# First FFN's RMS norm moved onto the transposed row blocks, with the rotary tables and weight rounding rescheduled

A Trainium2 kernel in Tile, reviewed for correctness before it was run.

## The reference

~~~python
import math
import jax, jax.numpy as jnp
from jax import lax
import numpy as np
D_MODEL = 1024
BATCH = 1
SEQ = 512
DEPTH = 1
PLE_DIM = 256
D_FF = 2816
C_CONV = D_MODEL
CONV_WIDTH = 31
HEAD_DIM = 128
HEADS_PER_GROUP = 4
GROUPS = ((128, 1), (512, 4), (2048, 16))
N_GROUPS = len(GROUPS)
N_HEADS = HEADS_PER_GROUP * N_GROUPS
ATTN_W = N_HEADS * HEAD_DIM
ATTN_OUT_W = HEADS_PER_GROUP * HEAD_DIM
Q_BLOCK = 128
ROPE_THETA = 10000.0
EPS = 1e-6
NEG = -1e30
IN_SPLITS = (2 * C_CONV, ATTN_W, ATTN_W, ATTN_W, 2 * D_MODEL)
IN_W = sum(IN_SPLITS)
kernel_name = "hybrid_gated_conv_dilated_attn_block"
def rms_norm(x, g):
    xf = x.astype(jnp.float32)
    y = xf * lax.rsqrt(jnp.mean(xf * xf, axis=-1, keepdims=True) + EPS)
    return (y * g.astype(jnp.float32)).astype(x.dtype)
def layer_norm(x, g, b):
    xf = x.astype(jnp.float32)
    mu = jnp.mean(xf, axis=-1, keepdims=True)
    var = jnp.mean(jnp.square(xf - mu), axis=-1, keepdims=True)
    y = (xf - mu) * lax.rsqrt(var + EPS)
    return (y * g.astype(jnp.float32) + b.astype(jnp.float32)).astype(x.dtype)
def swiglu(x, w_gate, w_up, w_down):
    return (jax.nn.silu(x @ w_gate) * (x @ w_up)) @ w_down
def rotary(t, cos, sin):
    t1, t2 = jnp.split(t, 2, axis=-1)
    return jnp.concatenate([t1 * cos - t2 * sin, t2 * cos + t1 * sin], axis=-1).astype(t.dtype)
def dilated_window_attention(q, k, v, dilation, steps):
    b, s, h, hd = q.shape
    L = s // dilation
    nb = -(-L // Q_BLOCK)
    Lp = nb * Q_BLOCK
    def to_strided(t):
        t = t.reshape(b, L, dilation, h, hd).transpose(0, 2, 3, 1, 4)
        t = jnp.pad(t, ((0, 0), (0, 0), (0, 0), (0, Lp - L), (0, 0)))
        return t.reshape(b, dilation, h, nb, Q_BLOCK, hd)
    def with_prev(t):
        prev = jnp.concatenate([jnp.zeros_like(t[:, :, :, :1]), t[:, :, :, :-1]], axis=3)
        return jnp.concatenate([prev, t], axis=4)
    qb = to_strided(q)
    kw = with_prev(to_strided(k))
    vw = with_prev(to_strided(v))
    scores = jnp.einsum('bdhnqc,bdhnkc->bdhnqk', qb, kw).astype(jnp.float32) * (hd ** -0.5)
    qi = jnp.arange(Q_BLOCK)[:, None]
    ki = jnp.arange(2 * Q_BLOCK)[None, :]
    dist = qi + Q_BLOCK - ki
    k_abs = jnp.arange(nb)[:, None, None] * Q_BLOCK - Q_BLOCK + ki[None]
    valid = (dist >= 0)[None] & (dist <= steps)[None] & (k_abs >= 0)
    scores = jnp.where(valid, scores, NEG)
    m = jnp.max(scores, axis=-1, keepdims=True)
    e = jnp.exp(scores - m)
    den = jnp.sum(e, axis=-1)
    o = jnp.einsum('bdhnqk,bdhnkc->bdhnqc', e, vw.astype(jnp.float32)) / den[..., None]
    lse = m[..., 0] + jnp.log(den)
    o = o.reshape(b, dilation, h, Lp, hd)[:, :, :, :L].transpose(0, 3, 1, 2, 4).reshape(b, s, h, hd)
    lse = lse.reshape(b, dilation, h, Lp)[..., :L].transpose(0, 3, 1, 2).reshape(b, s, h)
    return o.astype(q.dtype), lse
def conformer_conv(a_glu, w_dw, b_dw, g_ln, b_ln, w_out):
    a, gate = jnp.split(a_glu, 2, axis=-1)
    a = a * jax.nn.sigmoid(gate)
    a = lax.conv_general_dilated(
        a, w_dw[:, None, :].astype(a.dtype), window_strides=(1,),
        padding=[(CONV_WIDTH - 1, 0)],
        dimension_numbers=('NWC', 'WIO', 'NWC'),
        feature_group_count=C_CONV) + b_dw
    a = jax.nn.silu(layer_norm(a, g_ln, b_ln))
    return a @ w_out
def setup_inputs(seed: int = 0) -> dict:
    key = jax.random.key(seed)
    ks = iter(jax.random.split(key, 32))
    f32 = jnp.float32
    def w(shape, fan_in, scale=1.0):
        return jax.random.normal(next(ks), shape, f32) * (scale * fan_in ** -0.5)
    def gain(shape):
        return 1.0 + 0.02 * jax.random.normal(next(ks), shape, f32)
    def bias(shape):
        return 0.02 * jax.random.normal(next(ks), shape, f32)
    x = jax.random.normal(next(ks), (BATCH, SEQ, D_MODEL), f32)
    p = jax.random.normal(next(ks), (DEPTH, BATCH, SEQ, PLE_DIM), f32)
    positions = jnp.broadcast_to(jnp.arange(SEQ, dtype=jnp.int32)[None], (BATCH, SEQ))
    L = DEPTH
    return {
        "x": x, "p": p, "positions": positions,
        "g_ffn1": gain((L, D_MODEL)),
        "w_ffn1_gate": w((L, D_MODEL, D_FF), D_MODEL),
        "w_ffn1_up": w((L, D_MODEL, D_FF), D_MODEL),
        "w_ffn1_down": w((L, D_FF, D_MODEL), D_FF),
        "g_mix": gain((L, D_MODEL)),
        "w_in": w((L, D_MODEL, IN_W), D_MODEL),
        "w_dw": w((L, CONV_WIDTH, C_CONV), CONV_WIDTH),
        "b_dw": bias((L, C_CONV)),
        "g_conv_ln": gain((L, C_CONV)),
        "b_conv_ln": bias((L, C_CONV)),
        "w_conv_out": w((L, C_CONV, D_MODEL), C_CONV),
        "w_attn_out": w((L, ATTN_OUT_W, D_MODEL), ATTN_OUT_W),
        "w_mix_out": w((L, D_MODEL, D_MODEL), D_MODEL),
        "g_ffn2": gain((L, D_MODEL)),
        "w_ffn2_gate": w((L, D_MODEL, D_FF), D_MODEL),
        "w_ffn2_up": w((L, D_MODEL, D_FF), D_MODEL),
        "w_ffn2_down": w((L, D_FF, D_MODEL), D_FF),
        "g_ple": gain((L, D_MODEL)),
        "w_ple_gate": w((L, D_MODEL, D_MODEL), D_MODEL),
        "w_ple_proj": w((L, PLE_DIM, D_MODEL), PLE_DIM),
        "g_final": gain((D_MODEL,)),
    }
def reference(x, p, positions, g_ffn1, w_ffn1_gate, w_ffn1_up, w_ffn1_down, g_mix, w_in,
              w_dw, b_dw, g_conv_ln, b_conv_ln, w_conv_out, w_attn_out, w_mix_out,
              g_ffn2, w_ffn2_gate, w_ffn2_up, w_ffn2_down, g_ple, w_ple_gate, w_ple_proj,
              g_final):
    b, s, _ = x.shape
    inv_freq = ROPE_THETA ** (-jnp.arange(0, HEAD_DIM, 2, dtype=jnp.float32) / HEAD_DIM)
    ang = positions.astype(jnp.float32)[..., None] * inv_freq
    cos = jnp.cos(ang)[:, :, None, :].astype(x.dtype)
    sin = jnp.sin(ang)[:, :, None, :].astype(x.dtype)
    split_pts = list(np.cumsum(IN_SPLITS)[:-1])
    h = x
    for i in range(DEPTH):
        h = h + 0.5 * swiglu(rms_norm(h, g_ffn1[i]), w_ffn1_gate[i], w_ffn1_up[i], w_ffn1_down[i])
        u = rms_norm(h, g_mix[i])
        z = u @ w_in[i]
        a_glu, q, k, v, gate_logits = jnp.split(z, split_pts, axis=-1)
        y_conv = conformer_conv(a_glu, w_dw[i], b_dw[i], g_conv_ln[i], b_conv_ln[i], w_conv_out[i])
        q = rotary(q.reshape(b, s, N_HEADS, HEAD_DIM), cos, sin)
        k = rotary(k.reshape(b, s, N_HEADS, HEAD_DIM), cos, sin)
        v = v.reshape(b, s, N_HEADS, HEAD_DIM)
        outs, lses = [], []
        for gi, (window, dilation) in enumerate(GROUPS):
            hs = slice(gi * HEADS_PER_GROUP, (gi + 1) * HEADS_PER_GROUP)
            o_g, lse_g = dilated_window_attention(q[:, :, hs], k[:, :, hs], v[:, :, hs],
                                                  dilation, window // dilation)
            outs.append(o_g)
            lses.append(lse_g)
        alpha = jax.nn.softmax(jnp.stack(lses, axis=0), axis=0)
        o = jnp.sum(alpha[..., None].astype(q.dtype) * jnp.stack(outs, axis=0), axis=0)
        y_attn = o.reshape(b, s, ATTN_OUT_W) @ w_attn_out[i]
        g_a, g_b = jnp.split(jax.nn.sigmoid(gate_logits), 2, axis=-1)
        h = h + (g_a * y_conv + g_b * y_attn) @ w_mix_out[i]
        h = h + 0.5 * swiglu(rms_norm(h, g_ffn2[i]), w_ffn2_gate[i], w_ffn2_up[i], w_ffn2_down[i])
        gate = jax.nn.sigmoid(rms_norm(h, g_ple[i]) @ w_ple_gate[i])
        h = h + gate * (p[i] @ w_ple_proj[i])
    return rms_norm(h, g_final)
_drawn_inputs = setup_inputs
def setup_inputs(seed=0):
    import zlib
    import numpy as np
    out = dict(_drawn_inputs(seed))
    spreads = {}
    factors = {'g_ffn1': 6.951,
     'g_mix': 7.745,
     'b_dw': 39.76,
     'g_conv_ln': 190.581,
     'b_conv_ln': 184.285,
     'g_ffn2': 29.745,
     'g_ple': 200.0,
     'g_final': 22.633,
     'w_ple_gate': 17.519,
     'p': 3.375,
     'w_ple_proj': 3.372}
    for name, (base, spread) in spreads.items():
        noise = np.random.default_rng([zlib.crc32(name.encode()), seed]).standard_normal(out[name].shape)
        drawn = base * np.exp(spread * noise) if base else spread * noise
        out[name] = __import__('jax').numpy.asarray(drawn.astype(out[name].dtype))
    for name, factor in factors.items():
        out[name] = (out[name] * factor).astype(out[name].dtype)
    return out
~~~

## The kernel before

This version passed the check below.

Parts that the change does not touch are left out, as marked.

~~~python
import math
from contextlib import ExitStack
import numpy as np
import concourse.bass as bass
import concourse.tile as tile
from concourse import mybir
from concourse._compat import with_exitstack
F32 = mybir.dt.float32
F32R = mybir.dt.float32r
I32 = mybir.dt.int32
AF = mybir.ActivationFunctionType
OP = mybir.AluOpType
AX = mybir.AxisListType
PSUM = bass.MemoryType.PSUM
P = 128
S = 512
D = 1024
DF = 2816
KD = D // P
KF = DF // P
NB = S // P
HD = 128
NSLOT = 4
NG = 3
TAPS = 31
EPS = 1e-6
NEG = -1e30
ISQ = HD ** -0.5
DILATIONS = (1, 4, 16)
V_G1, V_GM, V_G2, V_GP, V_GF, V_BDW, V_GLN, V_BLN = (8 * i for i in range(8))
V_DW = 64
C_M = (0, 256, 768, 1280)
MAGIC = float(0x5F3759DF)
NT = 61
SLAB = 1024
NW = 16
RAW = 4
AHEAD = 2
N_NORM = {"1": ((1, 2), (1, 7)), "2": ((0, 6), (1, 3))}
FINAL = ("B21", "T3", "B22", "T4")
HOLD = 4
LEAD = {"T4": 5, "B11": 3, "B21": 3}
NEXT = 3
EARLIER = 4
FIRST = True
MORE = 1
SUMS = 2
A11, A12, A21, A22 = range(4)
PRODUCTS = ("B11", "B21", "T2", "T1", "T3", "B22", "T4")
MIXED = ("B11", "T1", "T2", "B22", "T3", "B21", "T4")
EARLY = 1
ROUNDS = ((0, 1), (1, 2), (3, 2), (5, 2), (7, 2), (9, 2))
PLAN = (("gu", 1), ("gu", 2), ("gu", 3), ("dn", 1), ("gu", 4), ("gu", 5), ("dn", 2), ("gu", 6), ("gu", 7), ("dn", 3),
        ("gu", 8), ("gu", 9), ("dn", 4), ("gu", 10), ("dp", 0), ("dn", 5))
HELD = (3, 5, 7)
BY_ = False
N_FORM = 10
N_LAST = 3
AFTER_M = {"B11": 2, "T1": 2, "T2": 2, "B22": 2, "T3": 2, "B21": 2, "T4": 2}
TABLES = {"T3": 1, "B22": 1}
TABLES_P = 1
TABLES_D = {"B21": 1, "T3": 1, "B22": 1}
QUOTA = {"T4": 2, "B11": 3, "B21": 2, "T2": 1, "T1": 3, "T3": 3, "B22": 3}
POOL_MIX = False
POOL_SUMS = False
POOLED = ("win", "v", "ao", "co")
RAISED = ("dp", "v0")
BY_DMA = ("B11", "B21", "T4")
N_GLU = (0, 0) + (6,) * 14
N_QK = ((2, 0, 1),) * 6
N_V0, N_V = 4, 1
N_TURN = 6
N_SOON = 2
N_GATE = 6
N_WARM = 10
# ... lines 76 to 83 left out
TWO_PI = _pieces()
ROUND = 12582912.0
# ... lines 86 to 89 left out
def ffn_order(n):
    out = [("gq", n, j, q) for j in range(EARLY) for q in range(4)]
    for step in PLAN:
        if step[0] == "dp":
            out += [("dp", n, step[1], x_) for x_ in range(2)]
        else:
            out += [(n, step, q) for q in PRODUCTS]
# ... lines 97 to 117 left out
def block_kernel(ctx: ExitStack, tc: tile.TileContext, a, out):
    nc = tc.nc
    V, A, PE, G = nc.vector, nc.scalar, nc.tensor, nc.gpsimd
    const = ctx.enter_context(tc.tile_pool(name="const", bufs=1))
    act = ctx.enter_context(tc.tile_pool(name="act", bufs=1))
    wts = ctx.enter_context(tc.tile_pool(name="wts", bufs=1))
    small = ctx.enter_context(tc.tile_pool(name="small", bufs=1))
    psum = ctx.enter_context(tc.tile_pool(name="psum", bufs=1, space=PSUM))
    dram = ctx.enter_context(tc.tile_pool(name="dram", bufs=1, space=bass.MemoryType.DRAM))
# ... lines 127 to 131 left out
    def T(n, dt=F32, w=S):
        return act.tile([P, w], dt, name=name(n), tag="t", bufs=NT)
    def by_class(t):
        return t.rearrange("p (i c) -> p c i", c=NB)
    def classes(t):
# ... lines 137 to 141 left out
    def bank(n="ps", tag="ps"):
        return psum.tile([P, S], F32, name=name(n), tag=tag, bufs=6 if tag == "ps" else 2)
    def tiny(n, w):
        return small.tile([P, w], F32, name=name(n), tag=f"tiny{w}", bufs=10)
# ... lines 146 to 148 left out
    def quarter(n, step, q):
# ... lines 150 to 155 left out
        return rows("w_ffn%s_down" % n, x_, 2 * ROUNDS[step[1]][0] + 2 * y)
    def rows(what, x_, k):
        src = a[what][4 * x_:4 * x_ + 4, :, k * P:(k + 2) * P].rearrange("m p i -> p m i")
        return [(slice(0, 4), slice(0, 2 * P), src)]
    def source(key):
# ... lines 161 to 169 left out
    def sources(key):
# ... lines 171 to 173 left out
        if key[0] == "v":
            return [(slice(2 * i, 2 * i + 2), slice(0, 2 * HD), blocks_of(a["w_v"][key[1], 2 * key[2] + i], 2)[:, :, HD:])
                    for i in range(2)]
        if key[0] == "gq":
            return quarter(key[1], ("gu", key[2]), key[3])
        if key[0] == "dp":
            return rows("w_ffn%s_down" % key[1], key[3], 2 * ROUNDS[key[2]][0])
        src = source(key)
        if len(src.shape) == 3:
            return [(slice(0, src.shape[1]), slice(0, src.shape[2]), src)]
        return [(None, slice(0, src.shape[-1]), src)]
    def blocks_of(t, k):
        return t.rearrange("p (k c) -> p k c", k=k)
    def places(t, srcs):
        for ks, cs, src in srcs:
            yield t[:, cs] if ks is None else blocks_of(t, SLAB // cols(srcs))[:, ks, cs], src
    def cols(srcs):
        return max(c.stop for _, c, _ in srcs)
    def by_dma(key):
        return product(key) in BY_DMA or key[0] in POOLED + RAISED or key[0] == "gq" and key[2] > 0
    def product(key):
        return key[2] if key[0] in ("1", "2", "m") else None
    def W(n, dt=F32):
        return wts.tile([P, SLAB], dt, name=name(n), tag="w", bufs=NW)
    def fetch(srcs, first_=False, hold=False):
        r = W("wh", F32R) if first_ else W("wr")
        if hold:
            V.memset(r[:, 0:1].bitcast(F32), 0.0)
        for to, src in places(r, srcs):
            (G if first_ else nc.sync).dma_start(to, src)
        return r if srcs[0][0] is not None else r[:, :cols(srcs)]
    def row_of(srcs):
        at, out = 0, []
# ... lines 207 to 211 left out
    def load_one(hold=False):
        i = state["load"]
        key = order[i]
        q = product(key)
        if key[0] == "gq" or q is None:
            raws[i] = fetch(sources(key), first_=key[0] in POOLED or key[0] == "gq" and by_dma(key), hold=hold)
        elif q == "B11":
            for z in (A21, A22, A11):
                quarters[key[:2], z] = fetch(quarter(key[0], key[1], z))
        elif q == (MIXED if key[0] == "m" else PRODUCTS)[1]:
            quarters[key[:2], A12] = fetch(quarter(key[0], key[1], A12))
        state["load"] = i + 1
    def sum_one():
        i = state["sum"]
        state["sum"] = i + 1
        q = product(order[i])
        if q is None:
            return
        def z(k, pop=False):
# ... lines 231 to 234 left out
        E = G if POOL_SUMS and k[1][0] == "dn" or POOL_MIX and k[0] == "m" else V
# ... lines 236 to 344 left out
    def ahead(what, one, to):
        while state[what] < min(to, len(order)):
            one()
    def soon_(i, to):
        while state["early"] < min(to + 1, len(order)):
            j = state["early"]
# ... lines 351 to 354 left out
    def slab(key):
# ... lines 356 to 370 left out
        return halves.pop(i)
    def mm3(ps, wh, wl, xh, xl, start, stop, part=False):
        PE.matmul(ps, wh, xh, start=start, stop=False, skip_group_check=part)
        PE.matmul(ps, wh, xl, start=False, stop=False, skip_group_check=part)
        PE.matmul(ps, wl, xh, start=False, stop=stop, skip_group_check=part)
    def unit(ps, key, xs, ks=range(KD), beside={}):
        h, l = slab(key)
        for k in ks:
# ... lines 379 to 381 left out
            mm3(ps, h[:, c], l[:, c], xs[k][0], xs[k][1], k == ks[0], k == ks[-1])
    def split(src, n, scale=None, w=S):
        h, l = T(n + "h", F32R), T(n + "l", F32R)
        hh, ll = h[:, :w], l[:, :w]
        if scale is None:
            A.activation(hh, src, AF.Copy)
            V.tensor_sub(ll, src, hh.bitcast(F32))
        else:
            A.activation(hh, src, AF.Copy, scale=scale)
            V.scalar_tensor_tensor(ll, src, scale, hh.bitcast(F32), op0=OP.mult, op1=OP.subtract)
        return hh, ll
    def scaled(src, n, scale, by=lambda t: t):
        u, h, l = T("u"), T(n + "h", F32R), T(n + "l", F32R)
        A.activation(by(u), src, AF.Copy, scale=scale)
        V.tensor_copy(h, u)
        V.tensor_sub(l, u, h.bitcast(F32))
        return u, (h, l)
    gx = const.tile([P, V_DW + KD * S], F32, name="gx")
    gains, res = gx[:, :V_DW], gx[:, V_DW:]
    taps = const.tile([P, KD * TAPS], F32, name="taps")
    ident = const.tile([P, P], F32, name="ident")
    freq = const.tile([P, 1], F32, name="freq")
    one = const.tile([P, P], F32, name="one")
    mean = const.tile([P, P], F32, name="mean")
    one_r = const.tile([P, P], F32R, name="one_r")
    warm = const.tile([P, 1], F32, name="warm")
    V.memset(one, 1.0)
    V.memset(mean, 1.0 / D)
    V.tensor_copy(one_r, one)
    A.activation(warm, mean[:, 0:1], AF.Silu)
    p = bank("warm")
    for _ in range(N_WARM):
        PE.matmul(p[:, :P], one, one, start=True, stop=True)
    p = None
    def gain(v, c):
        return gains[:, v + c:v + c + 1]
    def begin(norm):
        rs_ = [W("wr") for _ in range(2)]
        hl = [(W("wh", F32R), W("wl", F32R)) for _ in rs_]
        x = [res[:, :S] if c == 0 else T("x") for c in range(KD)]
        xs, us = [], {}
        cuts = [[(0, slice(0, 256)), (0, slice(512, 768))], [(0, slice(256, 512)), (0, slice(768, 1024))],
                [(1, slice(0, 512)), (1, slice(512, 1024))]]
        def piece(j, queue):
            for i, c in cuts[j]:
                g, at = divmod(c.start, S)
                src = quarter("1", ("gu", 0), (A11, A12)[i])[g][2]
                queue.dma_start(rs_[i][:, c], src[:, at:at + c.stop - c.start])
        def part(j):
# ... lines 431 to 445 left out
        for c in range(KD):
            us[c], z = scaled(by_class(x[c]), "xs", gain(V_G1, c), classes)
            xs.append(z)
            if c < 3:
                part(c)
            if c == HOLD:
                load_one(True)
            if c == KD - 1:
                split_one()
        for c in range(KD):
            norm.add(x[c])
        halves[0], halves[1] = hl
        return x, xs, us
    def rsqrt(m, y, t):
        V.tensor_scalar(t.bitcast(I32), m.bitcast(I32), 1, None, op0=OP.logical_shift_right)
        V.tensor_scalar(y.bitcast(I32), t.bitcast(I32), -1.0, MAGIC, op0=OP.mult, op1=OP.add)
        for _ in range(3):
            V.tensor_mul(t, m, y)
            V.scalar_tensor_tensor(t, t, -0.5, y, op0=OP.mult, op1=OP.mult)
            V.scalar_tensor_tensor(y, t, 1.5, y, op0=OP.add, op1=OP.mult)
    class Norm:
        def __init__(self):
            self.acc = self.last = None
        def add(self, t):
            sq = T("sq")
            A.activation(sq, t, AF.Square)
            self.flush()
            self.last = sq
        def flush(self):
            if self.acc is None:
                self.acc, self.last = self.last, None
            elif self.last is not None:
                V.tensor_add(self.acc, self.acc, self.last)
                self.last = None
        def total(self, m, by=None):
            every = [self.acc]
            if self.last is not None:
                every.append(self.last)
                self.last = None
            p = bank("ss")
            for b in range(NB):
                for i, t in enumerate(every):
                    PE.matmul(p[:, b:b + 1], by_class(t)[:, b] if by else t[:, b * P:(b + 1) * P], mean[:, 0:1], start=i == 0,
                              stop=i == len(every) - 1)
            V.tensor_scalar(m, p[:, :NB], EPS, None, op0=OP.add)
        def by_token(self, diag=True, *by):
            m, y, t = (small.tile([P, NB], F32, name=name(q), tag="nt" + q, bufs=2) for q in "myt")
            self.total(m, *by)
            rsqrt(m, y, t)
            if diag:
                yh, yl = (small.tile([P, NB], F32R, name=name(q), tag="nt" + q, bufs=2) for q in ("yh", "yl"))
                V.tensor_copy(yh, y)
                V.tensor_sub(yl, y, yh.bitcast(F32))
                self.diag = T("diag", F32R), T("diag", F32R)
                for d, z in zip(self.diag, (yh, yl)):
                    for b in range(NB):
                        V.tensor_scalar(d[:, b * P:(b + 1) * P], ident, z.bitcast(F32)[:, b:b + 1], None, op0=OP.mult)
            return y
        def spread(self):
            p = bank("R")
            PE.matmul(p, one_r, self.diag[0], start=True, stop=False)
            PE.matmul(p, one_r, self.diag[1], start=False, stop=True)
            self.diag = None
            return p
        def on_all(self):
            p, R = self.spread(), T("R")
            A.activation(R, p, AF.Copy)
            return R
    class Rows(Norm):
        def __init__(self):
            super().__init__()
            self.cols = tiny("rows", 2 * NB)
        def add(self, b, x_):
            A.activation(T("sq"), h[b][:, x_ * S:(x_ + 1) * S], AF.Square, scale=D ** -0.5,
                         accum_out=self.cols[:, x_ * NB + b:x_ * NB + b + 1])
        def total(self, m):
            V.scalar_tensor_tensor(m, self.cols[:, :NB], EPS, self.cols[:, NB:], op0=OP.add, op1=OP.add)
    jobs, later = [], []
    def job(f, a_=0.0, v=0.0, queue=jobs):
        queue.append((f, a_, v))
    def next_job(queue=None):
        f, a_, v = (queue or jobs or later).pop(0)
        if queue is not later:
            spend(a_, v)
        f()
    def work(t):
        while jobs and all(x_ + y <= t or not y for x_, y in zip(spent, jobs[0][1:])):
            next_job()
        spent[:] = [max(x_ - t, 0.0) for x_ in spent]
    lo, hi = slice(0, 256), slice(256, 512)
    def form_pair(x1, x2, parts_, tile_=None, first_of=None, by=V):
        second, t = [], {"tile": tile_} if first_of is None else first_of
        def sub(o, half, p_, q_):
            def f():
                if o not in t:
                    t[o] = T("t")
                by.tensor_sub(t[o][:, half], p_(), q_())
            job(f, queue=later)
        def put(names, src):
            w, at = 256 * len(names), []
            def first_():
                if w == 256:
# ... lines 548 to 595 left out
    def quarters_of(p, q, h, l, xs_):
# ... lines 597 to 602 left out
        for i, (o, c, th, tl) in enumerate(at):
            PE.matmul(o, l[:, c], th, start=False, stop=i >= len(at) - 2, skip_group_check=True)
    def rows_of(ps, q, h_, l_, xs_, beside=None):
        h_, l_ = (z.rearrange("p (m k i) -> p k m i", m=4, k=len(xs_)) for z in (h_, l_))
        at = [(ps[g], slice(g * P, (g + 1) * P), k, *x_) for k, x_ in enumerate(xs_) for g in range(2)]
# ... lines 608 to 612 left out
        for o, c, k, th, tl in at:
            PE.matmul(o, th[:, c], l_[:, k], start=False, stop=k == len(xs_) - 1, skip_group_check=True)
    def add(q, ps, factor=None):
        x_, half = GOES[q]
        for i, p in enumerate(ps):
# ... lines 618 to 631 left out
    BANKS = {"B11": "pa", "B21": "pe", "T2": "pa", "T1": "pd", "T3": "pa", "B22": "pd", "T4": "pa"}
    GOES = {"B11": (0, 0), "B21": (0, 0), "T2": (0, 1), "T1": (1, 1), "T3": (1, 1), "B22": (0, 1), "T4": (1, 0)}
    h = [res[:, b * D:(b + 1) * D] for b in range(NB)]
    def ffn(n, xs, u, norm, out_, soon_=None, last_=None):
# ... lines 636 to 654 left out
        def plain(us_, beside):
            ps = bank("pg"), bank("pu")
            for k in range(KD):
# ... lines 658 to 661 left out
                for g, p in ((0, ps[0]), (4, ps[1])):
                    c = slice((g + k % 4) * P, (g + k % 4 + 1) * P)
                    mm3(p, h[:, c], l[:, c], xs[k][0], xs[k][1], k == 0, k == KD - 1)
            return ps
        def gated(pgs, pus):
            tg, tu = [T("tg") for _ in pgs], [T("tu") for _ in pus]
            for t, p in zip(tg, pgs):
                job(lambda t=t, p=p: V.tensor_mul(t, p, R[0]), v=0.69)
                job(lambda t=t: A.activation(t, t, AF.Silu), 0.63)
            for t, p, g in zip(tu, pus, tg):
                job(lambda t=t, p=p, g=g: V.tensor_mul(t, p, g), v=0.69)
            early.append(tu)
        def forms():
            second, parts_ = [], []
            def put(c, names, src):
# ... lines 677 to 682 left out
                second.append(lambda: job(end, v=0.69))
            def flush(n):
                while len(second) > n:
                    second.pop(0)()
            def sub(o, p_, q_):
                job(lambda: V.tensor_sub(o, p_, q_), v=0.43)
            for c in range(4):
                for q, (k, half) in {"B11": (c, lo), "B21": (c + 4, lo), "B22": (c + 4, hi)}.items():
                    xn[c][q] = tuple(z[:, half] for z in xs[k])
            t12s = [T("t") for _ in range(4)]
            for c, t12 in enumerate(t12s):
                x1, x2 = u[c], u[c + 4]
                sub(t12[:, lo], x1[:, hi], x1[:, lo])
                sub(t12[:, hi], x2[:, hi], t12[:, lo])
                put(c, ("T1", "T2"), t12)
                flush(2)
            def others():
                for c, t12 in enumerate(t12s):
                    x1, x2 = u.pop(c), u.pop(c + 4)
                    t34 = T("t")
                    sub(t34[:, lo], x2[:, hi], x1[:, hi])
                    sub(t34[:, hi], x2[:, lo], t12[:, hi])
                    put(c, ("T3", "T4"), t34)
                    flush(2)
                flush(0)
            return others
        R, half_r = [], []
        spent[:] = 0.0, 0.0
        def token():
            y = norm.by_token(True, *([True] if n == "1" else []))
            t = tiny("half", NB)
            V.tensor_scalar(t, y, 0.5, None, op0=OP.mult)
            half_r.append(t)
        done = []
        for half in range(2):
            us_ = [lambda i=i: slab(("gq", n, 0, 2 * half + i)) for i in range(2)]
            fs = {k: f for (at, k), f in zip(N_NORM[n], (token, lambda: R.append(norm.on_all()))) if at == half}
            if soon_ and half == 0:
                fs[2] = soon_
            done.append(plain(us_, fs))
            if half == (n == "1"):
                others = forms()
            if n == "2":
                work(10.9)
        if n == "1":
            gated(*done)
            others()
            work(10.9)
        else:
            others()
            gated(*done)
            work(10.9)
        done = others = None
        def both_halves(half):
            return bass.AP(tensor=R[0].tensor, offset=R[0].offset + half.start, ap=[R[0].ap[0], [0, 2], [1, 256]])
        def gate_up(j):
            ps = {q: bank(q) for q in ("pa", "pe", "pd")}
            t = {}
            us_ = W("u")
            if waiting:
                form()
            both = us_.rearrange("p (c s) -> p c s", s=S)
            for q in PRODUCTS:
                wh, wl = slab((n, ("gu", j), q))
                p = ps[BANKS[q]]
                while any(q not in z for z in xn):
                    next_job()
                quarters_of(p, q, wh, wl, [z[q] for z in xn])
                if q in ("B11", "T2", "T1"):
                    t[q] = T("p")
                    A.activation(t[q], p, AF.Copy)
                    spend(0.63)
                elif q == "T4":
                    while "done" not in t:
                        next_job()
                    V.tensor_mul(both[:, :, lo], p.rearrange("p (c s) -> p c s", s=256),
                                 t["gate"].rearrange("p (c s) -> p c s", s=256))
                    spend(0, 0.69)
                    keep(j, [both[:, i] for i in range(2)], us_)
                    if j not in HELD:
                        form()
                else:
                    z = t[{"B21": "B11", "T3": "T1", "B22": "T2"}[q]]
                    V.tensor_add(z, z, p)
                    spend(0, 0.69)
                    if q != "T3":
                        zs = z.rearrange("p (c s) -> p c s", s=256)
                        r_ = both_halves(lo if q == "B21" else hi)
                        job(lambda zs=zs, r_=r_: V.tensor_mul(zs, zs, r_), 0, 0.69)
                    if q == "B21":
                        job(lambda z=z: (A.activation(z, z, AF.Silu), t.update(gate=z)), 0.63)
                    elif q == "B22":
                        job(lambda z=z: A.activation(z, z, AF.Silu), 0.63)
                        job(lambda: t.update(done=V.tensor_mul(
                            both[:, :, hi], t["T1"].rearrange("p (c s) -> p c s", s=256),
                            t["T2"].rearrange("p (c s) -> p c s", s=256))), 0, 0.69)
                work(2.88)
                for _ in range(min(QUOTA.get(q, 0), len(later))):
                    next_job(later)
                background(TABLES.get(q, 0))
                if turns:
                    turns.pop(0)()
        ending = []
        def down(r):
            at, k_ = ROUNDS[r]
            ps = banks()
            last = r == len(ROUNDS) - 1
            for q in PRODUCTS:
                wh, wl = slab((n, ("dn", r), q))
                for k in range(k_):
                    while q not in pairs.get(at + k, ()):
                        next_job(later)
                p = ps[BANKS[q]]
                rows_of(p, q, wh, wl, [pairs[at + k].pop(q) for k in range(k_)], last_[0] if last and q == "T4" else None)
                add(q, p, half_r[0])
                if last and q == "T4":
                    last_[1]()
                for f in ending:
                    f()
                ending[:] = [lambda q=q: finish(out_, q)] if last and q in FINAL else []
                if not last:
                    background(TABLES_D.get(q, 0))
                work(k_ * 1.3)
        def down_plain(r):
            at, k_ = (2 * z for z in ROUNDS[r])
            for x_ in range(2):
                wh, wl = (z.rearrange("p (m k i) -> p k m i", m=4, k=k_) for z in slab(("dp", n, r, x_)))
                for two in ((0, 1), (2, 3)):
                    while any(at + i not in hid for i in range(k_)):
                        next_job(later)
                    each = [(bank("pd"), b, slice(b * P, (b + 1) * P)) for b in two]
                    for p, b, c in each:
                        for i in range(k_):
                            PE.matmul(p, hid[at + i][0][:, c], wh[:, i], start=i == 0, stop=False)
                            PE.matmul(p, hid[at + i][1][:, c], wh[:, i], start=False, stop=False)
                    for p, b, c in each:
                        for i in range(k_):
                            PE.matmul(p, hid[at + i][0][:, c], wl[:, i], start=False, stop=i == k_ - 1)
                    for p, b, c in each:
                        t = h[b][:, x_ * S:(x_ + 1) * S]
                        V.scalar_tensor_tensor(t, p, half_r[0][:, b:b + 1], t, op0=OP.mult, op1=OP.add)
                    spend(0, 1.5)
                    for _ in range(min(6, len(later))):
                        next_job(later)
                    background(2 * TABLES_P)
                    work(2 * k_ * 0.68)
            hid.clear()
        for key in PLAN:
            if key[0] == "gu":
                if key[1] == KF // 2 - 1:
                    keep(0, early[0])
                    early[0] = None
                if n == "1" and key[1] == 2:
                    tables()
                gate_up(key[1])
                if key[1] == KF // 2 - 1:
                    xn.clear()
                    xs.clear()
            elif key[0] == "dp":
                while waiting:
                    form()
                down_plain(key[1])
            else:
                down(key[1])
        work(999)
        return ending
    def finish(norm, q):
        if q in FINAL:
            x_, half = GOES[q]
            for i in range(2):
                norm.add(2 * half + i, x_)
    bg = []
    def background(n):
        for _ in range(min(n, len(bg))):
            bg.pop(0)()
    tabs = {}
    def tables():
        ip = act.tile([P, S], I32, name="ipos", tag="t", bufs=NT)
# ... lines 861 to 865 left out
        def do(f, *p, **q):
            bg.append(lambda: f(*p, **q))
        def less(t, k, w):
            do(V.scalar_tensor_tensor, t, k, -w, t, op0=OP.mult, op1=OP.add)
        def reduce(t):
            do(V.tensor_scalar, n, t, 1.0 / (2.0 * math.pi), ROUND, op0=OP.mult, op1=OP.add)
            do(V.tensor_scalar, n, n, -ROUND, None, op0=OP.add)
            for w in c[:3]:
                less(t, n, w)
        do(V.tensor_copy, classes(ang), by_class(ip))
        do(V.tensor_scalar, ang, ang, freq, None, op0=OP.mult)
        do(V.tensor_scalar, ip, ang, 1.0 / (2.0 * math.pi), None, op0=OP.mult)
# ... lines 878 to 890 left out
        reduce(ang)
        do(V.tensor_scalar, ang, ang, 3.1415925, -3.1415925, op0=OP.min, op1=OP.max)
        def end():
            A.activation(sin, ang, AF.Sin)
            V.scalar_tensor_tensor(n, ang, -1.0, ang, op0=OP.mult, op1=OP.max)
            V.tensor_scalar(n, n, -1.0, math.pi / 2, op0=OP.mult, op1=OP.add)
            A.activation(cos, n, AF.Sin)
            V.tensor_scalar(sin[0:64], sin[0:64], -1.0, None, op0=OP.mult)
        bg.append(end)
    norm = Norm()
    x, xs, u1 = begin(norm)
    norm.flush()
    def row_block(b, j):
        p = bank("tp", "cv")
        for i in range(KD // 2):
            PE.transpose(p[:, i * P:(i + 1) * P], by_class(x[4 * j + i])[:, b], ident)
        A.activation(h[b][:, j * S:(j + 1) * S], p, AF.Copy)
    def over(xs, v, ks, us_=None):
        for k in ks:
            if us_ is None:
                xs[k] = split(flipped(k), "xs", gain(v, k))
            else:
                us_[k], xs[k] = scaled(flipped(k), "xs", gain(v, k))
    turns = [lambda b=b, j=j: row_block(b, j) for j in (1, 0) for b in reversed(range(NB))]
    low, mid, high = range(2), range(2, KD // 2), range(KD // 2, KD)
    us, unorm = [None] * KD, Rows()
    ending = ffn("1", xs, u1, norm, unorm, None, [lambda: over(us, V_GM, low), lambda: over(us, V_GM, mid)])
    x.clear()
    background(len(bg))
    mask = T("mask")
    for at, w, c in ((2 * P, P, P), (3 * P, P, C_M[2] - P)):
        nc.sync.dma_start(mask[:, at:at + w], a["cst"][:, c:c + w])
    window = T("window")[:, :2 * P]
    for c in range(NB):
        nc.sync.dma_start(window[c * P // NB:(c + 1) * P // NB, :],
                          a["cst"].rearrange("(i c) k -> c i k", c=NB)[c][:, C_M[0]:C_M[0] + 2 * P])
    bg.append(lambda: V.tensor_copy(mask[:, :2 * P].rearrange("p (z c i) -> p z c i", z=2, c=NB),
                                    window.rearrange("p (z i c) -> p z c i", z=2, c=NB)))
    conv = {}
    summed = []
    def conv_start(cs, glus):
        accs = []
        for c, g in zip(cs, glus):
            acc = psum.tile([P, S], F32, name=name("acc"), tag="cv", bufs=2)
            accs.append(acc)
            w = taps[:, c * TAPS + 30:c * TAPS + 31]
            bg.append(lambda acc=acc, g=g, w=w, c=c: V.tensor_scalar(
                acc, g, w, gain(V_BDW, c), op0=OP.mult, op1=OP.add))
        for s in range(1, TAPS):
            if s == 3 and cs[0]:
                bg.append(lambda: sum_up((cs[0] - 2, cs[0] - 1)))
            for c, g, acc in zip(cs, glus, accs):
                w = taps[:, c * TAPS + 30 - s:c * TAPS + 31 - s]
                bg.append(lambda acc=acc, g=g, w=w, s=s: V.scalar_tensor_tensor(
                    acc[:, s:], g[:, :S - s], w, acc[:, s:], op0=OP.mult, op1=OP.add))
        def end(c, acc):
            t = T("cv")
            A.activation(classes(t), by_class(acc), AF.Copy)
            conv[c] = t
        for c, acc in zip(cs, accs):
            bg.append(lambda c=c, acc=acc: end(c, acc))
        if cs[1] == KD - 1:
            bg.append(lambda: sum_up(cs))
    def sum_up(cs):
        if not summed:
# ... lines 956 to 962 left out
    def glu(c, p1, p2, tg, g_, halves_=(0, 1)):
        if 0 in halves_:
            V.tensor_mul(tg, p1, R[0])
            A.activation(tg, tg, AF.Sigmoid)
            background(N_GLU[2 * c])
        if 1 in halves_:
            V.tensor_mul(p2, p2, R[0])
            V.tensor_mul(by_class(g_), classes(p2), classes(tg))
            background(N_GLU[2 * c + 1])
            glus.append(g_)
    for c in range(KD):
        z = c, bank("pb"), bank("pa"), T("gg"), T("glu")
        if c == 0:
            ws = [slab(("win", m)) for m in (8, 0)]
            for k in range(KD):
# ... lines 978 to 980 left out
                i = slice(k * P, (k + 1) * P)
                for p, (wh, wl) in zip(z[1:3], ws):
                    mm3(p, wh[:, i], wl[:, i], *us[k], k == 0, k == KD - 1)
            rcols.append(unorm.by_token())
            ws = wh = wl = p = None
            late = z
        else:
            unit(z[1], ("win", 8 + c), us, range(KD), {KD - 1: lambda: R.append(unorm.on_all())} if c == 1 else {})
            if late:
                glu(*late)
                late = None
            glu(*z, (0,))
            unit(z[2], ("win", c), us)
            glu(*z, (1,))
        if c == 1:
            rc, rs = tabs["cos"], tabs["sin"]
            V.tensor_mul(rc, rc, R[0])
            V.tensor_mul(rs, rs, R[0])
        if c % 2:
            conv_start((c - 1, c), glus)
            glus = []
    R, rcls = R[0], rcols[0]
    z = None
    def exchange(what, w, by_blk, by_cls):
        for i, (src, dst) in enumerate((by_blk, by_cls)):
            if src is None:
                continue
            t = dram.tile([S, w], F32, name=name(what))
# ... lines 1009 to 1012 left out
            for c in range(NB):
# ... lines 1014 to 1016 left out
                else:
                    nc.sync.dma_start(blk[c], src[z])
            if not i:
                nc.sync.dma_start(dst, cls)
    soon = []
    between = []
    def some(n):
        for _ in range(min(n, len(soon))):
            soon.pop(0)()
    def rotary(p, n, extra, blk, dma, fill=(lambda: None,) * 2):
        sw, t = T("sw"), T("rot")
        V.tensor_mul(t, p, rc)
        A.activation(sw[0:64], p[64:128], AF.Copy)
        A.activation(sw[64:128], p[0:64], AF.Copy)
        some(N_SOON)
        fill[0]()
        while between:
            between.pop(0)()
        background(extra[0])
# ... lines 1036 to 1057 left out
    class Attention:
# ... lines 1059 to 1084 left out
        def scores(self, xs):
            return {i + 4: lambda x=x: self.score((x, x + 1)) for i, x in enumerate(xs) if i % 2 == 0}
        def last(self):
            return self.scores(range(NB, 2 * NB))
        def soft(self, xs):
# ... lines 1090 to 1102 left out
        def weigh(self, part):
# ... lines 1104 to 1113 left out
            else:
# ... lines 1115 to 1118 left out
                V.tensor_mul(t, t, own)
        def scale(self, xs):
            for x in xs:
                t, _ = self.place(x)
# ... lines 1123 to 1179 left out
        def fill(self, n):
            def nothing():
                pass
            def scale():
                self.weigh(1)
                self.scale(range(NB))
# ... lines 1186 to 1263 left out
    def root():
        lead.pop("mean")
        ln.by_token()
    def spread():
        lead["R"] = ln.spread()
    def both(f, p, g, q):
# ... lines 1270 to 1273 left out
    lns += [nothing, nothing, root, nothing, nothing, spread, lambda: normal((0, 1, 2, 3)),
            both(normal, (4, 5), swish, (0, 1)), both(normal, (6, 7), swish, (2, 3)),
            lambda: (lead.clear(), swish((4, 5))), lambda: swish((6, 7))]
    def half():
        if not bg and lns:
            lns.pop(0)()
# ... lines 1280 to 1319 left out
    BY = G if BY_ else V
# ... lines 1321 to 1364 left out
    row, gf = dram.tile([1, D], F32, name="row"), [T("gf") for _ in range(2)]
# ... lines 1366 to 1464 left out
def _constants():
    freq = 10000.0 ** (-np.arange(0, HD, 2) / HD)
    return np.concatenate([_masks(), np.tile(freq, 2)[:, None].astype(np.float32)], axis=1)
# ... lines 1468 to 1496 left out
def kernel(**inputs):
# ... lines 1498 to 1501 left out
    aps = {n[3:]: nc.dram_tensor(n, v.shape, mybir.dt.from_np(v.dtype), kind="ExternalInput").ap()
           for n, v in arrays.items()}
    y = nc.dram_tensor("out_y", (S, D), F32, kind="ExternalOutput").ap()
# ... lines 1505 to 1509 left out
~~~

## The change

The first FFN's norm statistic is now taken from the row-block transposes, through ScalarE's Square with an accumulator, instead of from squared columns and matmuls with `mean`. The transposes run inside the second half of the first plain product. The norm's diagonal and its broadcast `R` become hooks of the first `gate_up`, so TensorE need not wait for them. The rotary tables move out of the FFN into the background work of the input projection, more weight slabs are rounded by DMA, and the early hidden pair is kept one step sooner.

~~~diff
--- before.py
+++ after.py
@@ -35,9 +35,9 @@
 SLAB = 1024
 NW = 16
 RAW = 4
 AHEAD = 2
-N_NORM = {"1": ((1, 2), (1, 7)), "2": ((0, 6), (1, 3))}
+N_NORM = ((0, 6), (1, 3))
 FINAL = ("B21", "T3", "B22", "T4")
 HOLD = 4
 LEAD = {"T4": 5, "B11": 3, "B21": 3}
 NEXT = 3
@@ -56,11 +56,8 @@
 BY_ = False
 N_FORM = 10
 N_LAST = 3
 AFTER_M = {"B11": 2, "T1": 2, "T2": 2, "B22": 2, "T3": 2, "B21": 2, "T4": 2}
-TABLES = {"T3": 1, "B22": 1}
-TABLES_P = 1
-TABLES_D = {"B21": 1, "T3": 1, "B22": 1}
 QUOTA = {"T4": 2, "B11": 3, "B21": 2, "T2": 1, "T1": 3, "T3": 3, "B22": 3}
 POOL_MIX = False
 POOL_SUMS = False
 POOLED = ("win", "v", "ao", "co")
@@ -189,9 +186,10 @@
             yield t[:, cs] if ks is None else blocks_of(t, SLAB // cols(srcs))[:, ks, cs], src
     def cols(srcs):
         return max(c.stop for _, c, _ in srcs)
     def by_dma(key):
-        return product(key) in BY_DMA or key[0] in POOLED + RAISED or key[0] == "gq" and key[2] > 0
+        return (product(key) in BY_DMA or key[0] in POOLED + RAISED or key[:2] == ("gq", "2")
+                or key[0] in ("1", "2") and key[1] == ("gu", EARLY))
     def product(key):
         return key[2] if key[0] in ("1", "2", "m") else None
     def W(n, dt=F32):
         return wts.tile([P, SLAB], dt, name=name(n), tag="w", bufs=NW)
@@ -414,9 +412,9 @@
         PE.matmul(p[:, :P], one, one, start=True, stop=True)
     p = None
     def gain(v, c):
         return gains[:, v + c:v + c + 1]
-    def begin(norm):
+    def begin():
         rs_ = [W("wr") for _ in range(2)]
         hl = [(W("wh", F32R), W("wl", F32R)) for _ in rs_]
         x = [res[:, :S] if c == 0 else T("x") for c in range(KD)]
         xs, us = [], {}
@@ -451,10 +449,8 @@
             if c == HOLD:
                 load_one(True)
             if c == KD - 1:
                 split_one()
-        for c in range(KD):
-            norm.add(x[c])
         halves[0], halves[1] = hl
         return x, xs, us
     def rsqrt(m, y, t):
         V.tensor_scalar(t.bitcast(I32), m.bitcast(I32), 1, None, op0=OP.logical_shift_right)
@@ -476,22 +472,22 @@
                 self.acc, self.last = self.last, None
             elif self.last is not None:
                 V.tensor_add(self.acc, self.acc, self.last)
                 self.last = None
-        def total(self, m, by=None):
+        def total(self, m):
             every = [self.acc]
             if self.last is not None:
                 every.append(self.last)
                 self.last = None
             p = bank("ss")
             for b in range(NB):
                 for i, t in enumerate(every):
-                    PE.matmul(p[:, b:b + 1], by_class(t)[:, b] if by else t[:, b * P:(b + 1) * P], mean[:, 0:1], start=i == 0,
+                    PE.matmul(p[:, b:b + 1], t[:, b * P:(b + 1) * P], mean[:, 0:1], start=i == 0,
                               stop=i == len(every) - 1)
             V.tensor_scalar(m, p[:, :NB], EPS, None, op0=OP.add)
-        def by_token(self, diag=True, *by):
+        def by_token(self, diag=True):
             m, y, t = (small.tile([P, NB], F32, name=name(q), tag="nt" + q, bufs=2) for q in "myt")
-            self.total(m, *by)
+            self.total(m)
             rsqrt(m, y, t)
             if diag:
                 yh, yl = (small.tile([P, NB], F32R, name=name(q), tag="nt" + q, bufs=2) for q in ("yh", "yl"))
                 V.tensor_copy(yh, y)
@@ -514,10 +510,10 @@
     class Rows(Norm):
         def __init__(self):
             super().__init__()
             self.cols = tiny("rows", 2 * NB)
-        def add(self, b, x_):
-            A.activation(T("sq"), h[b][:, x_ * S:(x_ + 1) * S], AF.Square, scale=D ** -0.5,
+        def add(self, b, x_, src=None):
+            A.activation(T("sq"), h[b][:, x_ * S:(x_ + 1) * S] if src is None else src, AF.Square, scale=D ** -0.5,
                          accum_out=self.cols[:, x_ * NB + b:x_ * NB + b + 1])
         def total(self, m):
             V.scalar_tensor_tensor(m, self.cols[:, :NB], EPS, self.cols[:, NB:], op0=OP.add, op1=OP.add)
     jobs, later = [], []
@@ -695,8 +691,9 @@
                 sub(t12[:, lo], x1[:, hi], x1[:, lo])
                 sub(t12[:, hi], x2[:, hi], t12[:, lo])
                 put(c, ("T1", "T2"), t12)
                 flush(2)
+            flush(0)
             def others():
                 for c, t12 in enumerate(t12s):
                     x1, x2 = u.pop(c), u.pop(c + 4)
                     t34 = T("t")
@@ -708,47 +705,62 @@
             return others
         R, half_r = [], []
         spent[:] = 0.0, 0.0
         def token():
-            y = norm.by_token(True, *([True] if n == "1" else []))
+            y = norm.by_token()
             t = tiny("half", NB)
             V.tensor_scalar(t, y, 0.5, None, op0=OP.mult)
             half_r.append(t)
         done = []
         for half in range(2):
             us_ = [lambda i=i: slab(("gq", n, 0, 2 * half + i)) for i in range(2)]
-            fs = {k: f for (at, k), f in zip(N_NORM[n], (token, lambda: R.append(norm.on_all()))) if at == half}
-            if soon_ and half == 0:
-                fs[2] = soon_
+            fs = {}
+            if n == "1" and half:
+                fs = {k: turns.pop(0) for k in range(KD)}
+            elif n == "2":
+                fs = {k: f for (at, k), f in zip(N_NORM, (token, lambda: R.append(norm.on_all()))) if at == half}
+                if half == 0:
+                    fs[2] = soon_
             done.append(plain(us_, fs))
             if half == (n == "1"):
                 others = forms()
             if n == "2":
                 work(10.9)
+        hooks = {}
         if n == "1":
+            while jobs:
+                next_job()
+            def spread(done=done, others=others):
+                R.append(norm.on_all())
+                gated(*done)
+                while jobs:
+                    next_job()
+                others()
+                done.clear()
+            hooks = {"B11": token, "B21": spread}
+        else:
             gated(*done)
             others()
-            work(10.9)
-        else:
-            others()
-            gated(*done)
             work(10.9)
         done = others = None
         def both_halves(half):
             return bass.AP(tensor=R[0].tensor, offset=R[0].offset + half.start, ap=[R[0].ap[0], [0, 2], [1, 256]])
         def gate_up(j):
-            ps = {q: bank(q) for q in ("pa", "pe", "pd")}
-            t = {}
+            ps, t = {}, {}
             us_ = W("u")
             if waiting:
                 form()
             both = us_.rearrange("p (c s) -> p c s", s=S)
             for q in PRODUCTS:
                 wh, wl = slab((n, ("gu", j), q))
+                if BANKS[q] not in ps:
+                    ps[BANKS[q]] = bank(BANKS[q])
                 p = ps[BANKS[q]]
                 while any(q not in z for z in xn):
                     next_job()
                 quarters_of(p, q, wh, wl, [z[q] for z in xn])
+                if q in hooks:
+                    hooks.pop(q)()
                 if q in ("B11", "T2", "T1"):
                     t[q] = T("p")
                     A.activation(t[q], p, AF.Copy)
                     spend(0.63)
@@ -778,11 +790,8 @@
                             t["T2"].rearrange("p (c s) -> p c s", s=256))), 0, 0.69)
                 work(2.88)
                 for _ in range(min(QUOTA.get(q, 0), len(later))):
                     next_job(later)
-                background(TABLES.get(q, 0))
-                if turns:
-                    turns.pop(0)()
         ending = []
         def down(r):
             at, k_ = ROUNDS[r]
             ps = banks()
@@ -799,10 +808,8 @@
                     last_[1]()
                 for f in ending:
                     f()
                 ending[:] = [lambda q=q: finish(out_, q)] if last and q in FINAL else []
-                if not last:
-                    background(TABLES_D.get(q, 0))
                 work(k_ * 1.3)
         def down_plain(r):
             at, k_ = (2 * z for z in ROUNDS[r])
             for x_ in range(2):
@@ -823,18 +830,15 @@
                         V.scalar_tensor_tensor(t, p, half_r[0][:, b:b + 1], t, op0=OP.mult, op1=OP.add)
                     spend(0, 1.5)
                     for _ in range(min(6, len(later))):
                         next_job(later)
-                    background(2 * TABLES_P)
                     work(2 * k_ * 0.68)
             hid.clear()
         for key in PLAN:
             if key[0] == "gu":
-                if key[1] == KF // 2 - 1:
+                if key[1] == KF // 2 - 2:
                     keep(0, early[0])
                     early[0] = None
-                if n == "1" and key[1] == 2:
-                    tables()
                 gate_up(key[1])
                 if key[1] == KF // 2 - 1:
                     xn.clear()
                     xs.clear()
@@ -896,15 +900,15 @@
             V.tensor_scalar(n, n, -1.0, math.pi / 2, op0=OP.mult, op1=OP.add)
             A.activation(cos, n, AF.Sin)
             V.tensor_scalar(sin[0:64], sin[0:64], -1.0, None, op0=OP.mult)
         bg.append(end)
-    norm = Norm()
-    x, xs, u1 = begin(norm)
-    norm.flush()
+    norm = Rows()
+    x, xs, u1 = begin()
     def row_block(b, j):
         p = bank("tp", "cv")
         for i in range(KD // 2):
             PE.transpose(p[:, i * P:(i + 1) * P], by_class(x[4 * j + i])[:, b], ident)
+        norm.add(b, j, p)
         A.activation(h[b][:, j * S:(j + 1) * S], p, AF.Copy)
     def over(xs, v, ks, us_=None):
         for k in ks:
             if us_ is None:
@@ -915,9 +919,9 @@
     low, mid, high = range(2), range(2, KD // 2), range(KD // 2, KD)
     us, unorm = [None] * KD, Rows()
     ending = ffn("1", xs, u1, norm, unorm, None, [lambda: over(us, V_GM, low), lambda: over(us, V_GM, mid)])
     x.clear()
-    background(len(bg))
+    tables()
     mask = T("mask")
     for at, w, c in ((2 * P, P, P), (3 * P, P, C_M[2] - P)):
         nc.sync.dma_start(mask[:, at:at + w], a["cst"][:, c:c + w])
     window = T("window")[:, :2 * P]
@@ -991,12 +995,13 @@
                 late = None
             glu(*z, (0,))
             unit(z[2], ("win", c), us)
             glu(*z, (1,))
-        if c == 1:
+        if c == 0:
+            background(10)
             rc, rs = tabs["cos"], tabs["sin"]
-            V.tensor_mul(rc, rc, R[0])
-            V.tensor_mul(rs, rs, R[0])
+            for t in (rc, rs):
+                bg.append(lambda t=t: V.tensor_mul(t, t, R[0]))
         if c % 2:
             conv_start((c - 1, c), glus)
             glus = []
     R, rcls = R[0], rcols[0]
~~~

## The check

The check is the build for the chip, then a run in the instruction-level simulator with its race detector on. The run must end, and the outputs must be finite and agree with the reference within bounds. The ways it can end:

A. it passes
B. a data race: two accesses to the same memory (SBUF, PSUM or DRAM) that nothing orders, a PSUM bank conflict among them
C. a semaphore race: a wait that different increments can meet, or an increment or clear that is not ordered with a wait and can change what the wait sees
D. deadlock or hang: instructions wait on each other for ever, whether the build finds the cycle, the simulator stops, or the run times out
E. NaN or inf turns up in an output or on the way
F. wrong values: finite, but they differ from the reference by more than the check allows
G. a read of memory that was never written or still holds another tile's data, or an access out of bounds
H. the build refuses the kernel: no space, an operand or instruction that the hardware rules do not allow, or a check of the builder such as low-precision accumulation
I. the chip stops the program with an error

## The review, before the run

**PSUM, tag "ps", six slots. This is the place that deserves the least trust.**
- In FFN1 both `plain` calls leave four banks (pg, pu, pg, pu) live until `gated`, and `gated` needs `R[0]`.
- The first `gate_up` then writes `pa` (B11) and `pe` (B21), which makes six. The B21 hook calls `norm.on_all()`, and `spread` writes `bank("R")`, a seventh.
- The four plain banks wait for `R`. `pa` is used again by T2, T3 and T4, and T4 needs `t["gate"]`, which needs `R`.
- Only `pe` can come free. Its accessors are the B21 matmuls and `V.tensor_add(z, z, p)`, which the code issues after the hook.
- That add needs only `t["B11"]`, a copy of `pa` whose "t" slot is written before `R`'s. Nothing in it depends on `R`. VectorE can run it ahead of the blocked `tensor_mul(t, p, R[0])`.
- `pe` is then released, `R` takes the slot, `gated` drains four banks, and `pd` follows at T1. There is no cycle, but the margin is exactly one bank. `token` takes no bank, because `Rows.total` reads `cols`.

**Row blocks.**
- `turns` holds eight entries, and `{k: turns.pop(0) for k in range(KD)}` takes all eight.
- x[0] aliases `res[:, :S]`, which is `h[0][:, :S]`. The order is j=1 then j=0 with b descending, so (0,0) is last, after every other read of x[0].
- The "cv" tag has two slots. Each "tp" bank is freed by its own Square and Copy.

**Norm values.**
- Square with `scale=D ** -0.5` gives x²/D. Each `cols[:, x_ * NB + b]` is written once, so all eight columns exist before `total` adds the halves and EPS.
- Column b is token class b, matching `by_class` in the old path, and partition i of `h[b]`. `diag`, `R` and `half_r` therefore keep their layout.

**Hooks and jobs.**
- `flush(0)` plus `while jobs` puts T1 and T2 into `xn` before `gate_up(1)`. T3 and T4 are queued by `others()` at B21, and `while any(q not in z for z in xn)` forces them.
- `R` is appended before `both_halves` reads it. `early` is filled long before `keep(0, early[0])`.
- In FFN2 `gated` now precedes `others`, with `R` made in half 1 at k=3.

**"t" slots, 61.**
- Around `gu 9`: xn and xs take about 32, R 1, and the copies 3. Two pairs take about 16 if each takes eight tiles, which the omitted forming code would settle. The split early pair takes 4, plus temporaries.
- That is just under 61, and FFN1 no longer holds the table tiles there. Pairs 7 and 8 drain in `dn 4` without waiting for `dp`.

**Rotary tables.**
- `tables()` queues its work after FFN1. `background(10)` runs part at c=0, and the two multiplications by `R[0]` are queued behind the rest.
- `R` is appended in the c=1 unit, before the first nonzero `N_GLU` call. The loop then runs 14 × 6 = 84 jobs.
- The lambdas therefore run before `R, rcls = R[0], rcols[0]` rebinds the name, unless the tables hold more than about 90 jobs. The visible code suggests far fewer.
- `tabs` must be filled at the `tables()` call itself. The visible `end` does not set it, which fits.

**Weights, tag "w", 16 slots.**
- `by_dma` now covers all seven products of `("gu", 1)` and FFN2's `gq`. `load_one` already had the `gq` and `by_dma` case. Casting to F32R goes out on GpSimd, the issuer the Trainium skill's DMA page requires for a casting DMA.
- About 13 to 15 slabs are live at worst by estimate. The split code is not shown, so this stays a residual doubt.

**Safe.** Tile supplies the semaphores for the new accesses. No pool grows: "tiny8" already existed through `unorm`. The removed `by` arguments leave no visible caller. Later conv work lags by only a dozen or so jobs.

Chances: A 0.64, B 0.02, C 0.01, D 0.16, E 0.02, F 0.05, G 0.03, H 0.06, I 0.01.

Forecast: A.

## The result

The version deadlocked.

~~~text
DeadlockException: Deadlock detected!
Tile R_116_545 (needed by I-546, InstMatmult from kernel.py::502) is waiting for a slot of tag 'ps' of pool 'psum' (bufs=6); all of that tag's slots are held by pa_100_449, pe_115_520, pg_48_208, pg_56_272, pu_49_209, pu_57_273.
If the tiles on a line above must be live at the same time, raise bufs= for their tag or give some of them another tag.
  line 1510, in kernel: with tile.TileContext(nc) as tc:
~~~

## The repair

A later version passed the same check. Against the failing version:

~~~diff
--- before.py
+++ after.py
@@ -491,26 +491,26 @@
             if diag:
                 yh, yl = (small.tile([P, NB], F32R, name=name(q), tag="nt" + q, bufs=2) for q in ("yh", "yl"))
                 V.tensor_copy(yh, y)
                 V.tensor_sub(yl, y, yh.bitcast(F32))
                 self.diag = T("diag", F32R), T("diag", F32R)
                 for d, z in zip(self.diag, (yh, yl)):
                     for b in range(NB):
                         V.tensor_scalar(d[:, b * P:(b + 1) * P], ident, z.bitcast(F32)[:, b:b + 1], None, op0=OP.mult)
             return y
-        def spread(self):
-            p = bank("R")
+        def spread(self, tag="ps"):
+            p = bank("R", tag)
             PE.matmul(p, one_r, self.diag[0], start=True, stop=False)
             PE.matmul(p, one_r, self.diag[1], start=False, stop=True)
             self.diag = None
             return p
-        def on_all(self):
-            p, R = self.spread(), T("R")
+        def on_all(self, tag="ps"):
+            p, R = self.spread(tag), T("R")
             A.activation(R, p, AF.Copy)
             return R
     class Rows(Norm):
         def __init__(self):
             super().__init__()
             self.cols = tiny("rows", 2 * NB)
         def add(self, b, x_, src=None):
             A.activation(T("sq"), h[b][:, x_ * S:(x_ + 1) * S] if src is None else src, AF.Square, scale=D ** -0.5,
                          accum_out=self.cols[:, x_ * NB + b:x_ * NB + b + 1])
@@ -724,19 +724,19 @@
             if half == (n == "1"):
                 others = forms()
             if n == "2":
                 work(10.9)
         hooks = {}
         if n == "1":
             while jobs:
                 next_job()
             def spread(done=done, others=others):
-                R.append(norm.on_all())
+                R.append(norm.on_all("cv"))
                 gated(*done)
                 while jobs:
                     next_job()
                 others()
                 done.clear()
             hooks = {"B11": token, "B21": spread}
         else:
             gated(*done)
             others()
~~~

## Which parts matter

Each of these was run through the same check:

- only the part of the repair at lines 500 to 501 (from `def spread(self):`) of the failing version: deadlocked, as before
- the repair without its part at lines 733 to 733 (from `R.append(norm.on_all())`) of the failing version: deadlocked, as before

## Why

**The count.** Tag "ps" has six slots (`bufs=6 if tag == "ps" else 2`). In the first FFN, both trips of `done.append(plain(us_, fs))` write a `pg` and a `pu`, so four banks are filled. The changed code no longer calls `gated(*done)` before the first `gate_up`. It hangs that work on hooks: `hooks = {"B11": token, "B21": spread}`.

`gate_up` then writes `pa` for B11, the fifth bank, and `pe` for B21, the sixth. Right after the B21 matmuls comes `hooks.pop(q)()`, which runs `R.append(norm.on_all())`. That call reaches `p = bank("R")` and the matmul at kernel.py line 502: a seventh bank of the same tag.

The message matches: `R_116_545` waits, and two `pg`, two `pu`, one `pa` and one `pe` hold the tag.

**Waiter and holders in code order.** All six holders are first written before R's bank. All six have their last reads after it.
- The first `plain`'s pair, one `pg` and one `pu`, is passed to `gated` as `pgs` and read by `V.tensor_mul(t, p, R[0])`, queued by `gated` after `R` is appended.
- The second `plain`'s pair, the other `pg` and `pu`, is passed as `pus` and read by `V.tensor_mul(t, p, g)`, where `g` is the gate made from `R`.
- `pa` is written again by T2, T3 and T4. T4's read needs `t["gate"]`, which is scaled by `both_halves`, a view of `R[0]`.
- `pe` is read by `V.tensor_add(z, z, p)`, which stands after the hook.

Five of the six therefore need R's data before they can come free, and R needs one of the six slots.

The sixth, `pe`, does not need R's data. Its reader is only written later in the code, behind the `tensor_mul` instructions of `gated` on VectorE. The build still counted `pe` as held.

**What the evidence does not settle.** Nothing shown says why the `pe` add did not run ahead. The add may have been kept behind the earlier VectorE work. Then the seventh bank has no slot.

**Why the version before passed.** There, `N_NORM["1"]` put `token` and `on_all` inside the second `plain`, where four plain banks, the old statistic's `ss` bank and R fit in six. `gated(*done)` was also called before `gate_up` wrote any bank.

**The repair.** The deciding line is `R.append(norm.on_all("cv"))`. It takes R's bank from the "cv" tag, which has two slots. Before this point the visible code uses "cv" for the row blocks, whose banks are read by `norm.add(b, j, p)` and the Copy into `h[b]`, neither of which needs R. So R is written and copied to SBUF, `gated` drains the four plain banks, and T1's `pd` can take a freed one.

The added parameter in `spread` and `on_all` only carries the tag. Its default is still "ps". The run with only `def spread(self, tag="ps")` and its `bank("R", tag)` deadlocked as before, and so did the repair without the changed call. Both results fit: without that call R still comes from "ps".

This is a cure. R no longer competes with the banks that wait for it, and no tag grows. The other changes, such as the tables in background work, `by_dma`, the Square from the transposes and the earlier `keep`, stayed in the version that passed.

## On a chip

The build stops, so there is no program to run on a chip. If the same order were synchronised by hand with R reusing one of those six banks, the Trainium skill's PSUM page (VectorE's queue is strict FIFO) implies a hang: the `pe` add would sit behind a multiply that waits for R. That case was not run.

## The review in hindsight

The review found the place, counted the banks correctly ("a seventh") and saw that only `pe` could come free. The wrong step likely lies in "VectorE can run it ahead of the blocked `tensor_mul(t, p, R[0])`".

That assumed one thing without checking. It is that ready work on VectorE may be reordered past blocked work here.

The code gave reason for doubt. `hooks.pop(q)()` stands before `V.tensor_add(z, z, p)`, so in code order all six last reads come after R's first write.

A plan that needs an instruction to move past blocked work on an engine whose order `manual_schedule` fixes should make D the forecast. It received 0.16, although the review itself called the margin "exactly one bank".

## What to carry to other kernels

When work that drains buffers is moved later, list every tile of the tag in code order: first write and last read. Where `manual_schedule` fixes the engines' order, if a new tile's first write finds all slots taken by tiles whose last reads are written after it and need its data or stand behind an instruction that does, expect a deadlock, even when one of those reads has its data ready. A short-lived tile that unblocks the others should come from a tag whose holders do not wait for it; here, moving R to "cv" was enough.
